# A change to a kernel

A Trainium2 kernel in raw Bass. Each change is traced through the code before it is run; then its result is given, and at the end why.

## The inputs

From the reference program:

~~~python
D_MODEL = 1024
BATCH = 1
SEQ = 2048
DEPTH = 1
D_MIX = D_MODEL
D_POOL = D_MIX // 2
D_SGU = D_MIX - D_POOL
POOL_WINDOWS = (2, 4, 8, 16)
N_POOL_GROUPS = len(POOL_WINDOWS)
POOL_GROUP = D_POOL // N_POOL_GROUPS
N_SGU_HEADS = 4
SGU_HEAD = D_SGU // N_SGU_HEADS
CHUNK = 128
SPLITS = (D_POOL, 2 * D_POOL, 2 * D_POOL + D_SGU, 2 * D_POOL + 2 * D_SGU)
D_IN_PROJ = 2 * D_POOL + 3 * D_SGU
DEEPNORM_ALPHA = (2.0 * DEPTH) ** 0.25
DEEPNORM_BETA = (8.0 * DEPTH) ** -0.25
LN_EPS = 1e-5
kernel_name = "hybrid_pool_sgu_deepnorm_adaln"
_drawn_inputs = setup_inputs
def setup_inputs(seed: int = 0) -> dict:
    key = jax.random.key(seed)
    ks = jax.random.split(key, 16)
    f32 = jnp.float32
    x = jax.random.normal(ks[0], (BATCH, SEQ, D_MODEL), f32)
    c = jax.random.normal(ks[1], (BATCH, D_MODEL), f32)
    w_ada = jax.random.normal(ks[2], (DEPTH, D_MODEL, 3 * D_MODEL), f32) * (0.5 * D_MODEL ** -0.5)
    b_ada = jax.random.normal(ks[3], (DEPTH, 3 * D_MODEL), f32) * 0.02
    w_in = jax.random.normal(ks[4], (DEPTH, D_MODEL, D_IN_PROJ), f32) * D_MODEL ** -0.5
    w_pool = jax.random.normal(ks[5], (DEPTH, N_POOL_GROUPS, POOL_GROUP, POOL_GROUP), f32) * POOL_GROUP ** -0.5
    pool_scale = 1.0 + 0.1 * jax.random.normal(ks[6], (DEPTH, D_POOL), f32)
    sgu_ln_g = 1.0 + 0.1 * jax.random.normal(ks[7], (DEPTH, N_SGU_HEADS, SGU_HEAD), f32)
    sgu_ln_b = 0.02 * jax.random.normal(ks[8], (DEPTH, N_SGU_HEADS, SGU_HEAD), f32)
    w_sgu = jax.random.normal(ks[9], (DEPTH, N_SGU_HEADS, CHUNK, CHUNK), f32) * CHUNK ** -0.5
    b_sgu = 1.0 + 0.1 * jax.random.normal(ks[10], (DEPTH, N_SGU_HEADS, CHUNK), f32)
    w_out = jax.random.normal(ks[11], (DEPTH, D_MIX, D_MODEL), f32) * (D_MIX ** -0.5 * DEEPNORM_BETA)
    ln_g = 1.0 + 0.1 * jax.random.normal(ks[12], (DEPTH, D_MODEL), f32)
    ln_b = 0.02 * jax.random.normal(ks[13], (DEPTH, D_MODEL), f32)
    return {"x": x, "c": c, "w_ada": w_ada, "b_ada": b_ada, "w_in": w_in,
            "w_pool": w_pool, "pool_scale": pool_scale, "sgu_ln_g": sgu_ln_g,
            "sgu_ln_b": sgu_ln_b, "w_sgu": w_sgu, "b_sgu": b_sgu, "w_out": w_out,
            "ln_g": ln_g, "ln_b": ln_b}
def setup_inputs(seed=0):
    import zlib
    import numpy as np
    out = dict(_drawn_inputs(seed))
    spreads = {}
    factors = {'b_ada': 8.0,
     'pool_scale': 8.0,
     'sgu_ln_g': 8.0,
     'sgu_ln_b': 64.0,
     'b_sgu': 8.0,
     'ln_b': 2.772}
    for name, (base, spread) in spreads.items():
        noise = np.random.default_rng([zlib.crc32(name.encode()), seed]).standard_normal(out[name].shape)
        drawn = base * np.exp(spread * noise) if base else spread * noise
        out[name] = __import__('jax').numpy.asarray(drawn.astype(out[name].dtype))
    for name, factor in factors.items():
        out[name] = (out[name] * factor).astype(out[name].dtype)
    return out
~~~

## The kernel

This version passes the check below. Parts that the changes do not touch are left out, as marked.

~~~python
from contextlib import ExitStack
import concourse.bass as bass
from concourse import mybir
ALU = mybir.AluOpType
ACT = mybir.ActivationFunctionType
F32 = mybir.dt.float32
F32R = mybir.dt.float32r
P = 128
T = 512
TILES = T // P
G = 4
WINDOWS = (2, 4, 8, 16)
HALO = 16
EPS = 1e-5
V_UNITS = 4
IN_UNITS = V_UNITS + 4 * G
OUT_UNITS = 8
UNITS = IN_UNITS + OUT_UNITS
F_SLOTS = 2
S_SLOTS = 4
AHEAD = 2
MOD_COLS = 16
GATE_UNITS = 8
POOL_AFTER = (7, 10, 14, 18)
SGU_AFTER = (8, 10, 14, 18)
X_STATS_IN = {10: 0, 11: 1, 14: 2, 15: 3}
X_NORM_IN = {11: 0, 14: 1, 15: 2, 18: 3}
GATE_LOADS_IN = {5: 16, 6: 17, 7: 18, 8: 19, 9: 20, 10: 21, 11: 22, 12: 23}
GATE_SUM_FROM = 9
M_SLOTS = 6
GATE_SLOTS = 4
PE_MODS = (0, 1)
DVE_MODS = tuple(m for m in range(MOD_COLS) if m not in PE_MODS)
WARM_UP = (22, 1, 3, 0, 4)
V_C, V_SHIFT, V_SCALE, V_PS, V_LG, V_ROWS = 0, 8, 16, 24, 28, 32
class Steps:
    def __init__(self, sem, per_chunk):
        self.sem, self.per_chunk, self.n = sem, per_chunk, per_chunk
    def begin(self, chunk):
        assert self.n == self.per_chunk
        self.chunk, self.n = chunk, 0
    def then(self, eng, instruction):
        self.n += 1
        instruction.then_inc(self.sem, 1)
        eng.wait_ge(self.sem, self.chunk * self.per_chunk + self.n)
def hybrid_layer(nc, x, w_units, mod_units, vectors, b_gate, ln_g, ln_b, sgu_b, b_sgu, w_pool, w_sgu, out):
    D = x.shape[1]
    KT = D // P
    HALF = D // 2
    CHUNKS = x.shape[0] // T
    ALPHA = 2.0 ** 0.25
    assert D == 1024 and KT == 8 and CHUNKS >= 3 and UNITS % S_SLOTS == 0
    x_tiles = x.rearrange("(c j p) d -> c j p d", j=TILES, p=P)
    out_tiles = out.rearrange("(c j p) d -> c j p d", j=TILES, p=P)
    with ExitStack() as ctx:
        def sb(name, shape, dt=F32):
            return ctx.enter_context(nc.sbuf_tensor(name, shape, dt))
        def sem(name):
            return ctx.enter_context(nc.semaphore(name))
        hH, hL = sb("h_high", [P, KT, T], F32R), sb("h_low", [P, KT, T], F32R)
        yH, yL = sb("y_high", [P, KT, T], F32R), sb("y_low", [P, KT, T], F32R)
        wF = sb("w_float", [P, F_SLOTS, 1024])
        wH, wL = sb("w_high", [P, S_SLOTS, 1024], F32R), sb("w_low", [P, S_SLOTS, 1024], F32R)
        xn = sb("x_norm", [P, TILES, D])
        z = sb("z", [P, TILES, D])
        lngB, lnbB, gateB = sb("ln_g_rows", [P, D]), sb("ln_b_rows", [P, D]), sb("gate_rows", [P, D])
# ... lines 67 to 70 left out
        E = sb("sgu_bias", [P, G, P])
        ident, ones = sb("identity", [P, P]), sb("ones", [P, P])
        X = sb("xa", [P, HALO + T])
        S = [sb("sum_a", [P, HALO + T]), sb("sum_b", [P, HALO + T])]
# ... lines 75 to 77 left out
        tanh = sb("tanh", [P, T])
# ... lines 79 to 91 left out
        zst, zmv = sb("z_stats", [P, TILES, 2, 6]), sb("z_mean_var", [P, TILES, 2])
        vst, vmv = sb("v_stats", [P, TILES, G, 6]), sb("v_mean_var", [P, TILES, G, 2])
        xve, xrs = sb("x_var_eps", [P, TILES]), sb("x_rstd", [P, TILES])
        xoff, zoff = sb("x_offset", [P, TILES]), sb("z_offset", [P, TILES])
        zve, zrs = sb("z_var_eps", [P, TILES]), sb("z_rstd", [P, TILES])
        vve, vrs = sb("v_var_eps", [P, TILES, G]), sb("v_rstd", [P, TILES, G])
        spare = sb("spare", [P, 1])
        macc = gv
        wtF, wpF, sgubB, wsN = gateB[:, 0:HALF], sgb, mixed, yP
        bsgu_row, bgate_row = ug[0:1, :], z[0:1, 0, :]
        A = ctx.enter_context(nc.psum_tensor("bank_a", [P, 4, T], F32))
        B = ctx.enter_context(nc.psum_tensor("bank_b", [P, 4, T], F32))
# ... lines 104 to 106 left out
        z_landed = [sem(f"z_landed{j}") for j in range(TILES)]
        z_stored = [sem(f"z_stored{j}") for j in range(TILES)]
# ... lines 109 to 111 left out
        x_rstd, v_rstd, z_rstd = sem("x_rstd_ready"), sem("v_rstd_ready"), sem("z_rstd_ready")
        w_high, w_low = sem("w_high_ready"), sem("w_low_ready")
        unit_done = sem("unit_done")
# ... lines 115 to 124 left out
        x_stats, x_ready, x_turned = sem("x_stats_ready"), sem("x_norm_ready"), sem("x_turned")
        h_high, h_low = sem("h_high_ready"), sem("h_low_ready")
# ... lines 127 to 133 left out
        yp_ready, yp_high, yp_low = sem("yp_ready"), sem("yp_high_ready"), sem("yp_low_ready")
        ys_mixed, ys_ready = sem("sgu_mixed"), sem("ys_ready")
        ys_high, ys_low = sem("ys_high_ready"), sem("ys_low_ready")
        z_added, z_stats, z_ready = sem("z_added"), sem("z_stats_ready"), sem("z_ready")
        tail_offset, tail_normed, tail_scaled = sem("tail_offset"), sem("tail_normed"), sem("tail_scaled")
        tail_added, tail_halves = sem("tail_added"), sem("tail_half_ready")
        pool_steps = Steps(sem("pool_steps"), sum(range(2, 2 + G)) + 2 * G)
        v_steps, x_steps = Steps(sem("v_steps"), 2 * TILES), Steps(sem("x_steps"), 2 * TILES)
        z_steps = [Steps(sem("z_first_half_steps"), TILES), Steps(sem("z_second_half_steps"), 4 * TILES)]
        def wait(eng, s, value):
            if not isinstance(value, int) or value > 0:
                eng.wait_ge(s, value)
        def run_chunks(eng, chunk):
            chunk(0, True, False)
            with eng.Fori(1, CHUNKS - 1) as c:
                chunk(c, False, False)
            chunk(CHUNKS - 1, False, True)
        def m_sem(m):
            return m % M_SLOTS if m < MOD_COLS else m % GATE_SLOTS
        def m_slot(m):
            n = m_sem(m)
            return z[:, n, :] if n < TILES else (lngB, lnbB)[n - TILES][:, :]
# ... lines 156 to 160 left out
        def _(sp):
            def load_w(c, n):
                wait(sp, w_low, c * UNITS + n - F_SLOTS + 1)
                sp.dma_start(wF[:, n % F_SLOTS, :], w_units[n % UNITS]).then_inc(w_landed[n % F_SLOTS], 16)
# ... lines 165 to 193 left out
                    sp.dma_start(bsgu_row, b_sgu).then_inc(small_landed, 16)
            def chunk(c, first, last):
                for n in range(UNITS):
                    if n + 2 * AHEAD < UNITS or not last:
                        load_w(c, n + 2 * AHEAD)
                    if first and n == 7:
                        sp.dma_start(lngB[:, :], ln_g.broadcast_to([P, D])).then_inc(rows_landed, 16)
                        sp.dma_start(lnbB[:, :], ln_b.broadcast_to([P, D])).then_inc(rows_landed, 16)
                    if first and n in GATE_LOADS_IN:
                        load_m(GATE_LOADS_IN[n])
                    if first and n == 16:
                        sp.wait_ge(gate_added, GATE_UNITS - GATE_SLOTS + 1)
                        sp.dma_start(bgate_row, b_gate).then_inc(bgate_landed, 16)
                    if not first and 2 <= n < 2 + TILES:
                        j = n - 2
                        sp.wait_ge(z_ready, (c - 1) * TILES + j + 1)
                        sp.dma_start(out_tiles[c - 1, j], z[:, j, :]).then_inc(z_stored[j], 16)
                    if not last and 6 <= n < 6 + TILES:
                        j = n - 6
                        sp.wait_ge(x_turned, (c + 1) * KT)
                        sp.dma_start(xn[:, j, :], x_tiles[c + 1, j]).then_inc(xn_landed[j], 16)
                    if 17 <= n < 17 + TILES:
                        j = n - 17
                        if first:
                            sp.wait_ge(gate_added, GATE_UNITS + 1)
                            sp.wait_ge(gate_summed, 2)
                        else:
                            sp.wait_ge(z_stored[j], c * 16)
                        sp.dma_start(z[:, j, :], x_tiles[c, j]).then_inc(z_landed[j], 16)
            run_chunks(sp, chunk)
            for j in range(2):
                sp.wait_ge(z_ready, (CHUNKS - 1) * TILES + j + 1)
                sp.dma_start(out_tiles[CHUNKS - 1, j], z[:, j, :]).then_inc(z_stored[j], 16)
            for half in range(2):
                cut = slice(half * HALF, (half + 1) * HALF)
                for j, ready in ((2, tail_added), (3, tail_halves)):
                    sp.wait_ge(ready, half + 1)
                    sp.dma_start(out_tiles[CHUNKS - 1, j][:, cut], z[:, j, cut]).then_inc(z_stored[j], 16)
            for j in range(TILES):
                sp.wait_ge(z_stored[j], (CHUNKS + (j >= 2)) * 16)
        @block.gpsimd
        def _(pool):
            nc.gpsimd.memset(ident[:, :], 0.0).then_inc(ident_zero, 1)
            nc.gpsimd.memset(ones[:, :], 1.0).then_inc(const_ready, 1)
            nc.gpsimd.memset(minus_half[:, :], -0.5).then_inc(const_ready, 1)
            nc.gpsimd.memset(halo[:, :, :], 0.0).then_inc(const_ready, 1)
            pool.wait_ge(ident_zero, 1)
            nc.gpsimd.affine_select(out=ident[:, :], in_=ident[:, :], compare_op=ALU.not_equal, fill=1.0, base=0,
                                    pattern=[[-1, P]], channel_multiplier=1).then_inc(const_ready, 1)
            def rstd(ready, var_eps, rstd_out, exponent):
                nc.gpsimd.tensor_tensor(rstd_out, var_eps, exponent, ALU.pow).then_inc(ready, 1)
            def x_rstds(c, j):
                pool.wait_ge(x_stats, c * TILES + j + 1)
                rstd(x_rstd, xve[:, j:j + 1], xrs[:, j:j + 1], minus_half[:, 0:1])
            pool.wait_ge(const_ready, 4)
            for j in range(TILES):
                x_rstds(0, j)
            for t in range(HALO):
                nc.gpsimd.memset(count_inv[:, t:t + 1], 1.0 / (t + 1)).then_inc(const_ready, 1)
            pool.wait_ge(wsgu_landed, 16)
            ws = wsN[:, :].rearrange("p (h s) -> p h s", h=G)
            nc.gpsimd.affine_select(out=ws, in_=ws, compare_op=ALU.is_ge, fill=0.0, base=0,
                                    pattern=[[0, G], [-1, P]], channel_multiplier=1).then_inc(mask_ready, 1)
            def z_rstds(c, j):
                pool.wait_ge(z_stats, c * TILES + j + 1)
                rstd(z_rstd, zve[:, j:j + 1], zrs[:, j:j + 1], minus_half[:, 0:1])
            def chunk(c, first, last):
                if not first:
                    for j in range(TILES):
                        z_rstds(c - 1, j)
                for j in range(TILES):
                    pool.wait_ge(v_stats, c * TILES + j + 1)
                    rstd(v_rstd, vve[:, j, :], vrs[:, j, :], minus_half[:, :])
                if not last:
                    for j in range(TILES):
                        x_rstds(c + 1, j)
                if first:
                    pool.wait_ge(bgate_landed, 16)
                    pool.wait_ge(gate_added, GATE_UNITS)
                    nc.gpsimd.tensor_tensor(gateB[0:1, :], gateB[0:1, :], bgate_row, ALU.add).then_inc(gate_added, 1)
            run_chunks(pool, chunk)
            def tail_offset_of(j):
                pool.wait_ge(z_rstd, (CHUNKS - 1) * TILES + j + 1)
                nc.gpsimd.tensor_scalar(zoff[:, j:j + 1], zmv[:, j, 0:1], zrs[:, j:j + 1], -1.0,
                                        ALU.mult, ALU.mult).then_inc(tail_offset, 1)
            def tail_scale(j, cut):
                pool.wait_ge(tail_normed, j)
                nc.gpsimd.tensor_tensor(z[:, j, cut], z[:, j, cut], lngB[:, cut], ALU.mult).then_inc(tail_scaled, 1)
            z_rstds(CHUNKS - 1, 0)
            z_rstds(CHUNKS - 1, 1)
            tail_offset_of(1)
            tail_scale(1, slice(0, D))
            z_rstds(CHUNKS - 1, 2)
            tail_offset_of(2)
            tail_scale(2, slice(0, HALF))
            z_rstds(CHUNKS - 1, 3)
            for half in range(2):
                cut = slice(half * HALF, (half + 1) * HALF)
                pool.wait_ge(tail_scaled, half + 2)
                nc.gpsimd.tensor_tensor(z[:, 2, cut], z[:, 2, cut], lnbB[:, cut], ALU.add).then_inc(tail_added, 1)
        @block.scalar
        def _(act):
            def split_high(c, n):
                wait(act, unit_done, c * UNITS + n - S_SLOTS + 1)
                act.wait_ge(w_landed[n % F_SLOTS], (c * (UNITS // F_SLOTS) + n // F_SLOTS + 1) * 16)
                nc.scalar.activation(wH[:, n % S_SLOTS, :], wF[:, n % F_SLOTS, :], ACT.Copy).then_inc(w_high, 1)
            def h_evacuate(c, k):
                act.wait_ge(x_turned, c * KT + k + 1)
                wait(act, h_low, c * KT + k - 1)
                bank = B[:, k % 3 if isinstance(c, int) and c == 0 else k % 4, :]
                shift, scale = modc[:, k // 2, k % 2:k % 2 + 1], modc[:, k // 2, 2 + k % 2:3 + k % 2]
                nc.scalar.activation(hF[k % 2], bank, ACT.Identity, bias=shift, scale=scale)
                nc.scalar.activation(hH[:, k, :], bank, ACT.Identity, bias=shift, scale=scale).then_inc(h_high, 1)
# ... lines 307 to 319 left out
            def small_weights():
                act.wait_ge(wt_turned, 1)
                nc.scalar.activation(wtF, B[:, 3, :], ACT.Copy).then_inc(wt_ready, 1)
                nc.scalar.activation(wt[:, :, 0, :], B[:, 3, :].rearrange("p (h t) -> p h t", h=G), ACT.Copy)\
                    .then_inc(small_high, 1)
                act.wait_ge(small_landed, 48)
                nc.scalar.activation(wpH[:, :, :].rearrange("p g d -> p (g d)"), wpF[:, :], ACT.Copy)\
                    .then_inc(small_high, 1)
            def sgu_bias():
                act.wait_ge(e_done, 1)
                nc.scalar.activation(E[:, :, :].rearrange("p h t -> p (h t)"), B[:, 3, :], ACT.Copy, scale=0.5)\
                    .then_inc(small_high, 1)
            def chunk(c, first, last):
                for n in range(UNITS):
                    if (n + AHEAD < UNITS or not last) and not (first and n + AHEAD < V_UNITS):
                        split_high(c, n + AHEAD)
                    if n == V_UNITS:
                        act.wait_ge(unit_done, c * UNITS + V_UNITS)
                        for j in range(TILES):
                            nc.scalar.activation(gv[:, j, :], A[:, j, :], ACT.Gelu).then_inc(v_gelu, 1)
                    g, step = (n - V_UNITS - 1) // 4, (n - V_UNITS - 1) % 4
                    if n > V_UNITS and g < G:
                        act.wait_ge(unit_done, c * UNITS + n)
                        if step == 0:
                            wait(act, pooled, c * G + g)
                            nc.scalar.activation(X[:, HALO:], B[:, 0, :], ACT.Copy).then_inc(xa_copied, 1)
                        if step == 1:
                            nc.scalar.activation(tanh[:, :], B[:, 1, :], ACT.Tanh, scale=0.5).then_inc(ga_tanh, 1)
                            act.wait_ge(pooled, c * G + g + 1)
                            nc.scalar.activation(pH[:, :], S[(g + 1) % 2][:, HALO:], ACT.Copy).then_inc(p_high, 1)
                        if step == 2:
                            wait(act, ys_mixed, c * G + g)
                            nc.scalar.activation(ug[:, :], B[:, 2, :], ACT.Gelu).then_inc(u_gelu, 1)
                        if step == 3:
                            act.wait_ge(ga_gated, c * G + g + 1)
                            nc.scalar.activation(tanh[:, :], B[:, 3, :], ACT.Tanh, scale=0.5).then_inc(gb_tanh, 1)
                    for g in range(G):
                        if n == POOL_AFTER[g] + 2:
                            act.wait_ge(yp_ready, c * G + g + 1)
                            nc.scalar.activation(yH[:, g, :], yP[:, :], ACT.Copy).then_inc(yp_high, 1)
                        if n == SGU_AFTER[g] + 2:
                            act.wait_ge(ys_ready, c * G + g + 1)
                            nc.scalar.activation(yH[:, G + g, :], mixed[:, :], ACT.Copy).then_inc(ys_high, 1)
                    if first and n == V_UNITS + 1:
                        small_weights()
                    if first and n == V_UNITS + 2:
                        sgu_bias()
                    if V_UNITS < n <= V_UNITS + 2:
                        for j in range(2 * (n - V_UNITS - 1), 2 * (n - V_UNITS)):
                            act.wait_ge(v_norm, c * TILES + j + 1)
                            nc.scalar.activation(vH[:, j, :], gv[:, j, :], ACT.Copy).then_inc(v_high, 1)
                    if first and n == IN_UNITS - 1:
                        act.wait_ge(gate_summed, 2)
                        for half, bank in enumerate((A[:, 0, :], B[:, 0, :])):
                            nc.scalar.activation(gateB[:, half * HALF:(half + 1) * HALF], bank, ACT.Copy)\
                                .then_inc(gate_ready, 1)
                    if not last and IN_UNITS <= n < IN_UNITS + 4:
                        for k in range(2 * (n - IN_UNITS), 2 * (n - IN_UNITS) + 2):
                            h_evacuate(c + 1, k)
            run_chunks(act, chunk)
            for j in (1, 2):
                act.wait_ge(tail_offset, j)
                nc.scalar.activation(z[:, j, :], z[:, j, :], ACT.Identity, bias=zoff[:, j:j + 1],
                                     scale=zrs[:, j:j + 1]).then_inc(tail_normed, 1)
        @block.vector
        def _(dve):
            vec = nc.vector
            def split_low(c, n):
                dve.wait_ge(w_high, c * UNITS + n + 1)
                vec.tensor_tensor(wL[:, n % S_SLOTS, :], wF[:, n % F_SLOTS, :],
                                  wH[:, n % S_SLOTS, :].bitcast(F32), ALU.subtract).then_inc(w_low, 1)
            def h_split(c, k):
                dve.wait_ge(h_high, c * KT + k + 1)
                vec.tensor_tensor(hL[:, k, :], hF[k % 2], hH[:, k, :].bitcast(F32), ALU.subtract).then_inc(h_low, 1)
            def aggregate(steps, out_stats, in_stats, last_stats):
                steps.then(dve, last_stats)
                vec.memset(spare[:, :], 0.0)
                for o, i in zip(out_stats, in_stats):
                    last = vec.bn_aggr(o, i)
                steps.then(dve, last)
# ... lines 400 to 478 left out
            def small_weights():
                dve.wait_ge(small_high, 2)
                vec.tensor_tensor(wt[:, :, 1, :], wtF.rearrange("p (h t) -> p h t", h=G),
                                  wt[:, :, 0, :].bitcast(F32), ALU.subtract)\
                    .then_inc(small_low, 1)
                vec.tensor_tensor(wpL[:, :, :].rearrange("p g d -> p (g d)"), wpF[:, :],
                                  wpH[:, :, :].rearrange("p g d -> p (g d)").bitcast(F32), ALU.subtract)\
                    .then_inc(small_low, 1)
# ... lines 487 to 541 left out
            def y_low(c, g, high, low, row, src):
                dve.wait_ge(high, c * G + g + 1)
                vec.tensor_tensor(yL[:, row, :], src[:, :], yH[:, row, :].bitcast(F32), ALU.subtract).then_inc(low, 1)
            def v_stats_of(c, j):
                dve.wait_ge(v_gelu, c * TILES + j + 1)
                for h in range(G):
                    last = vec.bn_stats(vst[:, j, h, :], gv[:, j, h * P:(h + 1) * P])
                aggregate(v_steps, [vmv[:, j, h, :] for h in range(G)], [vst[:, j, h, :] for h in range(G)], last)
                vec.tensor_scalar(vve[:, j, :], vmv[:, j, :, 1], EPS, None, ALU.add).then_inc(v_stats, 1)
            def v_norm_of(c, j):
                dve.wait_ge(v_rstd, c * TILES + j + 1)
                for h in range(G):
                    head = gv[:, j, h * P:(h + 1) * P]
                    last = vec.tensor_scalar(head, head, vmv[:, j, h, 0:1], vrs[:, j, h:h + 1], ALU.subtract, ALU.mult)
                last.then_inc(v_norm, 1)
            def v_low_of(c, j):
                dve.wait_ge(v_high, c * TILES + j + 1)
                vec.tensor_tensor(vL[:, j, :], gv[:, j, :], vH[:, j, :].bitcast(F32), ALU.subtract).then_inc(v_low, 1)
            def z_half(c, j, half, bank):
                cut = slice(half * HALF, (half + 1) * HALF)
                if half == 0:
                    dve.wait_ge(z_landed[j], (c + 1) * 16)
                product = vec.tensor_tensor(tanh[:, :], bank[:, j, :], gateB[:, cut], ALU.mult)
                product.then_inc(z_added, 1)
                dve.wait_ge(z_added, c * 2 * TILES + half * TILES + j + 1)
                z_steps[half].then(dve, vec.scalar_tensor_tensor(out=z[:, j, cut], in0=z[:, j, cut], scalar=ALPHA,
                                                                 in1=tanh[:, :], op0=ALU.mult, op1=ALU.add))
                stats = vec.bn_stats(zst[:, j, half, :], z[:, j, cut])
                if half:
                    aggregate(z_steps[1], [zmv[:, j, :]], [zst[:, j, :, :].rearrange("p a b -> p (a b)")], stats)
                    vec.tensor_scalar(zve[:, j:j + 1], zmv[:, j, 1:2], EPS, None, ALU.add).then_inc(z_stats, 1)
            def z_norm(c, j):
                dve.wait_ge(z_rstd, c * TILES + j + 1)
                z_steps[1].then(dve, vec.scalar_tensor_tensor(out=z[:, j, :], in0=z[:, j, :], scalar=zmv[:, j, 0:1],
                                                              in1=lngB[:, :], op0=ALU.subtract, op1=ALU.mult))
                vec.scalar_tensor_tensor(out=z[:, j, :], in0=z[:, j, :], scalar=zrs[:, j:j + 1], in1=lnbB[:, :],
                                         op0=ALU.mult, op1=ALU.add).then_inc(z_ready, 1)
            def chunk(c, first, last):
                for steps in (pool_steps, v_steps, z_steps[0]):
                    steps.begin(c)
                if not first:
                    z_steps[1].begin(c - 1)
                if not last:
                    x_steps.begin(c + 1)
                for n in range(UNITS):
                    if (n + AHEAD < UNITS or not last) and not (first and n + AHEAD < V_UNITS):
                        split_low(c, n + AHEAD)
                    if not first and n < TILES + 1:
                        if n < TILES:
                            if n == 0:
                                dve.wait_ge(unit_done, c * UNITS)
                            z_half(c - 1, n, 1, B)
                        if n > 0:
                            z_norm(c - 1, n - 1)
                    if n == V_UNITS:
# ... lines 597 to 612 left out
                    for g in range(G):
# ... lines 614 to 617 left out
                        if n == SGU_AFTER[g] + 2:
                            dve.wait_ge(ys_mixed, c * G + g + 1)
                            dve.wait_ge(gb_gated, c * G + g + 1)
                            vec.tensor_tensor(mixed[:, :], mixed[:, :], sgb[:, :], ALU.mult).then_inc(ys_ready, 1)
                        if n == POOL_AFTER[g] + 2:
                            y_low(c, g, yp_high, yp_low, g, yP)
                        if n == SGU_AFTER[g] + 2:
                            y_low(c, g, ys_high, ys_low, G + g, mixed)
                    if n == V_UNITS + 1:
                        v_norm_of(c, 1)
                        v_stats_of(c, 2)
                        v_low_of(c, 0)
# ... lines 630 to 645 left out
                    if n >= IN_UNITS + 4:
                        j = n - IN_UNITS - 4
                        if j == 0:
                            if first:
                                dve.wait_ge(gate_ready, 2)
                                dve.wait_ge(rows_landed, 32)
                            dve.wait_ge(unit_done, c * UNITS + IN_UNITS + 4)
                        z_half(c, j, 0, A)
            run_chunks(dve, chunk)
            z_steps[1].begin(CHUNKS - 1)
            for j in range(TILES):
                dve.wait_ge(unit_done, CHUNKS * UNITS - TILES + j + 1)
                z_half(CHUNKS - 1, j, 1, B)
                if j == 1:
                    z_norm(CHUNKS - 1, 0)
                if j == 2:
                    dve.wait_ge(tail_scaled, 1)
                    vec.tensor_tensor(z[:, 1, :], z[:, 1, :], lnbB[:, :], ALU.add).then_inc(z_ready, 1)
            dve.wait_ge(tail_normed, 2)
            dve.wait_ge(tail_scaled, 2)
            vec.tensor_tensor(z[:, 2, HALF:], z[:, 2, HALF:], lngB[:, HALF:], ALU.mult).then_inc(tail_scaled, 1)
            dve.wait_ge(z_rstd, CHUNKS * TILES)
            for half in range(2):
                cut = slice(half * HALF, (half + 1) * HALF)
                zh = z[:, TILES - 1, cut]
                z_steps[1].then(dve, vec.scalar_tensor_tensor(out=zh, in0=zh, scalar=zmv[:, TILES - 1, 0:1],
                                                              in1=lngB[:, cut], op0=ALU.subtract, op1=ALU.mult))
                vec.scalar_tensor_tensor(out=zh, in0=zh, scalar=zrs[:, TILES - 1:TILES], in1=lnbB[:, cut],
                                         op0=ALU.mult, op1=ALU.add).then_inc(tail_halves, 1)
        @block.tensor
        def _(pe):
            mm = nc.tensor.matmul
            def product(bank, wh, wl, mh, ml, start, stop, passes=(0, 1, 2)):
                for n in passes:
                    last = mm(bank, wl if n == 2 else wh, ml if n == 1 else mh, start=start and n == 0,
                              stop=stop and n == 2)
                return last
            def token_unit(s, q, tiles, banks, actH, actL, j_order=range(TILES), parts=(0, 1),
                           passes=(0, 1, 2)):
                for j in j_order:
                    cut = slice(j * P, (j + 1) * P)
                    for a in parts:
                        k, row = tiles[a], slice(a * T, (a + 1) * T)
                        last = product(banks[:, j, :], actH[:, k, cut], actL[:, k, cut], wH[:, s, row], wL[:, s, row],
                                       start=(q == 0 and a == 0), stop=(q == 3 and a == 1), passes=passes)
                return last
# ... lines 692 to 699 left out
            def turn_x(c, k, bank):
                for j in range(TILES):
                    last = turn(c, k, bank, j)
                last.then_inc(x_turned, 1)
# ... lines 704 to 729 left out
            def sgu_bias():
                pe.wait_ge(small_landed, 48)
                pe.wait_ge(wt_ready, 1)
                pe.wait_ge(small_high, 1)
                for h in range(G):
                    cut = slice(h * P, (h + 1) * P)
                    mm(B[:, 3, cut], sgubB[:, cut], wtF[:, cut], start=True, stop=False)
                    last = mm(B[:, 3, cut], ones[0:1, :], bsgu_row[:, cut], start=False, stop=True)
                last.then_inc(e_done, 1)
# ... lines 739 to 759 left out
            for j in range(TILES):
# ... lines 761 to 763 left out
                for k in range(3):
                    last = turn(0, k, k, j)
                    if j == TILES - 1:
                        last.then_inc(x_turned, 1)
                if j in PE_MODS:
                    mod_own(j)
                warm(WARM_UP[j + 1])
            def more_h(ks):
                for k in ks:
                    pe.wait_ge(h_high, k - 2)
                    turn_x(0, k, k % 3)
            banks_of_group = ((0, xa_copied), (1, ga_gated), (2, u_gelu), (3, gb_gated))
            def chunk(c, first, last):
                for n in range(UNITS):
                    s = n % S_SLOTS
                    if not (last and n >= IN_UNITS + 4):
                        pe.wait_ge(w_low, c * UNITS + n + 1)
                    if n < V_UNITS:
                        if n == 0:
                            wait(pe, z_added, c * 2 * TILES - TILES)
                        tiles = (2 * n, 2 * n + 1)
                        if first:
                            for part in range(2):
                                if n == 0:
                                    if part == 1:
                                        mod_columns(1)
                                    pe.wait_ge(h_high, part + 1)
                                    token_unit(s, n, tiles, A, hH, hL, parts=(part,), passes=(0, 1))
                                    more_h((3 + part,))
# ... lines 793 to 807 left out
                    elif n < IN_UNITS:
# ... lines 809 to 828 left out
                        if first and n == IN_UNITS - 2:
                            pe.wait_ge(gate_added, GATE_UNITS + 1)
                            pe.wait_ge(yp_ready, G - 1)
                            pe.wait_ge(xa_copied, G)
                            for half, bank in enumerate((A[:, 0, :], B[:, 0, :])):
                                cut = slice(half * HALF, (half + 1) * HALF)
                                mm(bank, ones[:, :], gateB[:, cut], start=True, stop=True).then_inc(gate_summed, 1)
                    else:
                        half, q = (n - IN_UNITS) // 4, (n - IN_UNITS) % 4
                        if first and n == IN_UNITS:
                            pe.wait_ge(gate_ready, 2)
                        if half == 0 and not last:
                            for k in (2 * q, 2 * q + 1):
                                if q == 0:
                                    pe.wait_ge(x_ready, (c + 2) * TILES)
                                if k < 4:
                                    pe.wait_ge(banks_of_group[k][1], (c + 1) * G)
                                else:
                                    pe.wait_ge(h_high, (c + 1) * KT + k - 3)
                                turn_x(c + 1, k, k % 4)
                        if half == 0:
                            if q == 0:
                                pe.wait_ge(yp_ready, (c + 1) * G)
                                pe.wait_ge(ys_mixed, (c + 1) * G)
                            pe.wait_ge(yp_low, c * G + q + 1)
                            pe.wait_ge(ys_low, c * G + q + 1)
                        elif q == 0:
                            if last:
                                for _, freed in banks_of_group:
                                    pe.wait_ge(freed, (c + 1) * G)
                            else:
                                pe.wait_ge(h_high, (c + 2) * KT)
                        if last and half:
                            j = q
                            for i in range(4):
                                if j == 0:
                                    pe.wait_ge(w_low, c * UNITS + IN_UNITS + 4 + i + 1)
                                done = token_unit((IN_UNITS + 4 + i) % S_SLOTS, i, (i, G + i), B, yH, yL, (j,))
                            done.then_inc(unit_done, 1)
                        else:
                            token_unit(s, q, (q, G + q), A if half == 0 else B, yH, yL).then_inc(unit_done, 1)
            run_chunks(pe, chunk)
    return nc
def kernel(x, c, w_ada, b_ada, w_in, w_pool, pool_scale, sgu_ln_g, sgu_ln_b, w_sgu, b_sgu, w_out, ln_g, ln_b):
# ... lines 873 to 877 left out
    kt, half = d // P, d // 2
# ... lines 879 to 881 left out
    def by_rows(blocks):
        return np.ascontiguousarray(np.transpose(blocks, (1, 0, 2))).reshape(P, -1)
# ... lines 884 to 911 left out
    handles = [nc.dram_tensor("in_" + name, a.shape, mybir.dt.from_np(a.dtype), kind="ExternalInput").ap()
               for name, a in arrays.items()]
    out = nc.dram_tensor("out", x[0].shape, F32, kind="ExternalOutput").ap()
# ... lines 915 to 918 left out
~~~

## The check

Each version is built for the chip and then run in the instruction-level simulator with its race detector on. The run must end, and the outputs must be finite and agree with the reference within bounds. A version can fail by a data race, a semaphore race, a deadlock, NaN or inf, wrong values, a read of memory that it has not written, or a refusal by the build. The simulator fills memory that was never written with NaN and refuses most reads of bytes that still belong to an earlier tile. The race detector takes semaphore waits and drains, with what follows from them, as order. Queue order serves between TensorE's matmuls and transposes, except in the row-tile case below; on another engine it does not order a compute instruction's write after an earlier compute instruction's read, whatever the distance. It also counts as data races, when nothing orders them, two engines on one PSUM bank and 32-partition quadrant, reads included; two matmuls from different row tiles of one tiling mode into one bank and quadrant; and two Pool instructions in which different Q7 cores both read or both write the same 16 partitions, the cores being counted from each operand's start partition. A wait on an engine's compute instruction covers its earlier compute instructions. Most reads of SBUF or PSUM bytes last written under another tensor's name are refused, padding included.

## Change 1, to the kernel above

~~~diff
--- before.py
+++ after.py
@@ -23,6 +23,11 @@
 GATE_UNITS = 8
 POOL_AFTER = (7, 10, 14, 18)
 SGU_AFTER = (8, 10, 14, 18)
+LAST_SPLITS_IN = {18: (20,), 19: (21, 22), 20: (23, 24, 25, 26, 27)}
+LAST_ORDER = ((0, 0, (0, 1, 2)), (1, 0, (0, 1, 2)), (0, 0, (3,)), (1, 0, (3,)), (0, 1, (0, 1, 2, 3)),
+              (1, 1, (0, 1, 2, 3)), (2, 0, (0, 1, 2, 3)), (2, 1, (0, 1, 2, 3)), (3, 0, (0, 1, 2, 3)))
+LAST_DONE = ((0, 0), (1, 0), (0, 1), (1, 1), (2, 0), (2, 1), (3, 0), (3, 1), (3, 2))
+QUARTER = 256
 X_STATS_IN = {10: 0, 11: 1, 14: 2, 15: 3}
 X_NORM_IN = {11: 0, 14: 1, 15: 2, 18: 3}
 GATE_LOADS_IN = {5: 16, 6: 17, 7: 18, 8: 19, 9: 20, 10: 21, 11: 22, 12: 23}
@@ -97,6 +102,9 @@
         vve, vrs = sb("v_var_eps", [P, TILES, G]), sb("v_rstd", [P, TILES, G])
         spare = sb("spare", [P, 1])
         macc = gv
+        lastH, lastL = [t[:, :, :].rearrange("p k t -> p (k t)").rearrange("p (s n) -> p s n", n=1024)
+                        for t in (hH, hL)]
+        lst = sb("last_stats", [P, 4, 6])
         wtF, wpF, sgubB, wsN = gateB[:, 0:HALF], sgb, mixed, yP
         bsgu_row, bgate_row = ug[0:1, :], z[0:1, 0, :]
         A = ctx.enter_context(nc.psum_tensor("bank_a", [P, 4, T], F32))
@@ -135,8 +143,9 @@
         ys_mixed, ys_ready = sem("sgu_mixed"), sem("ys_ready")
         ys_high, ys_low = sem("ys_high_ready"), sem("ys_low_ready")
         z_added, z_stats, z_ready = sem("z_added"), sem("z_stats_ready"), sem("z_ready")
-        tail_offset, tail_normed, tail_scaled = sem("tail_offset"), sem("tail_normed"), sem("tail_scaled")
-        tail_added, tail_halves = sem("tail_added"), sem("tail_half_ready")
+        last_landed = [sem(f"last_w_landed{i}") for i in range(4)]
+        last_high, last_low, last_done = sem("last_w_high"), sem("last_w_low"), sem("last_block_done")
+        tail_halves, tail_steps = sem("tail_half_ready"), Steps(sem("tail_steps"), 0)
         pool_steps = Steps(sem("pool_steps"), sum(range(2, 2 + G)) + 2 * G)
         v_steps, x_steps = Steps(sem("v_steps"), 2 * TILES), Steps(sem("x_steps"), 2 * TILES)
         z_steps = [Steps(sem("z_first_half_steps"), TILES), Steps(sem("z_second_half_steps"), 4 * TILES)]
@@ -194,8 +203,11 @@
                     sp.dma_start(bsgu_row, b_sgu).then_inc(small_landed, 16)
             def chunk(c, first, last):
                 for n in range(UNITS):
-                    if n + 2 * AHEAD < UNITS or not last:
+                    if n + 2 * AHEAD < IN_UNITS + 4 or not last:
                         load_w(c, n + 2 * AHEAD)
+                    if last and 6 <= n < 6 + 4:
+                        sp.wait_ge(x_turned, CHUNKS * KT)
+                        sp.dma_start(xn[:, n - 6, :], w_units[IN_UNITS + 4 + n - 6]).then_inc(last_landed[n - 6], 16)
                     if first and n == 7:
                         sp.dma_start(lngB[:, :], ln_g.broadcast_to([P, D])).then_inc(rows_landed, 16)
                         sp.dma_start(lnbB[:, :], ln_b.broadcast_to([P, D])).then_inc(rows_landed, 16)
@@ -221,16 +233,16 @@
                             sp.wait_ge(z_stored[j], c * 16)
                         sp.dma_start(z[:, j, :], x_tiles[c, j]).then_inc(z_landed[j], 16)
             run_chunks(sp, chunk)
-            for j in range(2):
+            for j in range(TILES - 1):
                 sp.wait_ge(z_ready, (CHUNKS - 1) * TILES + j + 1)
                 sp.dma_start(out_tiles[CHUNKS - 1, j], z[:, j, :]).then_inc(z_stored[j], 16)
             for half in range(2):
                 cut = slice(half * HALF, (half + 1) * HALF)
-                for j, ready in ((2, tail_added), (3, tail_halves)):
-                    sp.wait_ge(ready, half + 1)
-                    sp.dma_start(out_tiles[CHUNKS - 1, j][:, cut], z[:, j, cut]).then_inc(z_stored[j], 16)
+                sp.wait_ge(tail_halves, half + 1)
+                sp.dma_start(out_tiles[CHUNKS - 1, TILES - 1][:, cut], z[:, TILES - 1, cut])\
+                    .then_inc(z_stored[TILES - 1], 16)
             for j in range(TILES):
-                sp.wait_ge(z_stored[j], (CHUNKS + (j >= 2)) * 16)
+                sp.wait_ge(z_stored[j], (CHUNKS + (j == TILES - 1)) * 16)
         @block.gpsimd
         def _(pool):
             nc.gpsimd.memset(ident[:, :], 0.0).then_inc(ident_zero, 1)
@@ -272,25 +284,8 @@
                     pool.wait_ge(gate_added, GATE_UNITS)
                     nc.gpsimd.tensor_tensor(gateB[0:1, :], gateB[0:1, :], bgate_row, ALU.add).then_inc(gate_added, 1)
             run_chunks(pool, chunk)
-            def tail_offset_of(j):
-                pool.wait_ge(z_rstd, (CHUNKS - 1) * TILES + j + 1)
-                nc.gpsimd.tensor_scalar(zoff[:, j:j + 1], zmv[:, j, 0:1], zrs[:, j:j + 1], -1.0,
-                                        ALU.mult, ALU.mult).then_inc(tail_offset, 1)
-            def tail_scale(j, cut):
-                pool.wait_ge(tail_normed, j)
-                nc.gpsimd.tensor_tensor(z[:, j, cut], z[:, j, cut], lngB[:, cut], ALU.mult).then_inc(tail_scaled, 1)
-            z_rstds(CHUNKS - 1, 0)
-            z_rstds(CHUNKS - 1, 1)
-            tail_offset_of(1)
-            tail_scale(1, slice(0, D))
-            z_rstds(CHUNKS - 1, 2)
-            tail_offset_of(2)
-            tail_scale(2, slice(0, HALF))
-            z_rstds(CHUNKS - 1, 3)
-            for half in range(2):
-                cut = slice(half * HALF, (half + 1) * HALF)
-                pool.wait_ge(tail_scaled, half + 2)
-                nc.gpsimd.tensor_tensor(z[:, 2, cut], z[:, 2, cut], lnbB[:, cut], ALU.add).then_inc(tail_added, 1)
+            for j in range(TILES):
+                z_rstds(CHUNKS - 1, j)
         @block.scalar
         def _(act):
             def split_high(c, n):
@@ -330,8 +325,8 @@
                 nc.scalar.activation(E[:, :, :].rearrange("p h t -> p (h t)"), B[:, 3, :], ACT.Copy, scale=0.5)\
                     .then_inc(small_high, 1)
             def chunk(c, first, last):
-                for n in range(UNITS):
-                    if (n + AHEAD < UNITS or not last) and not (first and n + AHEAD < V_UNITS):
+                for n in range(IN_UNITS + 1 if last else UNITS):
+                    if not (last and n in LAST_SPLITS_IN) and not (first and n + AHEAD < V_UNITS):
                         split_high(c, n + AHEAD)
                     if n == V_UNITS:
                         act.wait_ge(unit_done, c * UNITS + V_UNITS)
@@ -364,6 +359,14 @@
                         small_weights()
                     if first and n == V_UNITS + 2:
                         sgu_bias()
+                    if last and n in LAST_SPLITS_IN:
+                        for unit in LAST_SPLITS_IN[n]:
+                            if unit < IN_UNITS + 4:
+                                split_high(c, unit)
+                            else:
+                                i = unit - IN_UNITS - 4
+                                act.wait_ge(last_landed[i], 16)
+                                nc.scalar.activation(lastH[:, i, :], xn[:, i, :], ACT.Copy).then_inc(last_high, 1)
                     if V_UNITS < n <= V_UNITS + 2:
                         for j in range(2 * (n - V_UNITS - 1), 2 * (n - V_UNITS)):
                             act.wait_ge(v_norm, c * TILES + j + 1)
@@ -377,10 +380,6 @@
                         for k in range(2 * (n - IN_UNITS), 2 * (n - IN_UNITS) + 2):
                             h_evacuate(c + 1, k)
             run_chunks(act, chunk)
-            for j in (1, 2):
-                act.wait_ge(tail_offset, j)
-                nc.scalar.activation(z[:, j, :], z[:, j, :], ACT.Identity, bias=zoff[:, j:j + 1],
-                                     scale=zrs[:, j:j + 1]).then_inc(tail_normed, 1)
         @block.vector
         def _(dve):
             vec = nc.vector
@@ -557,13 +556,13 @@
             def v_low_of(c, j):
                 dve.wait_ge(v_high, c * TILES + j + 1)
                 vec.tensor_tensor(vL[:, j, :], gv[:, j, :], vH[:, j, :].bitcast(F32), ALU.subtract).then_inc(v_low, 1)
-            def z_half(c, j, half, bank):
+            def z_half(c, j, half, bank, nth):
                 cut = slice(half * HALF, (half + 1) * HALF)
                 if half == 0:
                     dve.wait_ge(z_landed[j], (c + 1) * 16)
                 product = vec.tensor_tensor(tanh[:, :], bank[:, j, :], gateB[:, cut], ALU.mult)
                 product.then_inc(z_added, 1)
-                dve.wait_ge(z_added, c * 2 * TILES + half * TILES + j + 1)
+                dve.wait_ge(z_added, c * 2 * TILES + nth + 1)
                 z_steps[half].then(dve, vec.scalar_tensor_tensor(out=z[:, j, cut], in0=z[:, j, cut], scalar=ALPHA,
                                                                  in1=tanh[:, :], op0=ALU.mult, op1=ALU.add))
                 stats = vec.bn_stats(zst[:, j, half, :], z[:, j, cut])
@@ -583,14 +582,14 @@
                     z_steps[1].begin(c - 1)
                 if not last:
                     x_steps.begin(c + 1)
-                for n in range(UNITS):
-                    if (n + AHEAD < UNITS or not last) and not (first and n + AHEAD < V_UNITS):
+                for n in range(IN_UNITS + 1 if last else UNITS):
+                    if not (last and n in LAST_SPLITS_IN) and not (first and n + AHEAD < V_UNITS):
                         split_low(c, n + AHEAD)
                     if not first and n < TILES + 1:
                         if n < TILES:
                             if n == 0:
                                 dve.wait_ge(unit_done, c * UNITS)
-                            z_half(c - 1, n, 1, B)
+                            z_half(c - 1, n, 1, B, TILES + n)
                         if n > 0:
                             z_norm(c - 1, n - 1)
                     if n == V_UNITS:
@@ -623,6 +622,15 @@
                             y_low(c, g, yp_high, yp_low, g, yP)
                         if n == SGU_AFTER[g] + 2:
                             y_low(c, g, ys_high, ys_low, G + g, mixed)
+                    if last and n in LAST_SPLITS_IN:
+                        for unit in LAST_SPLITS_IN[n]:
+                            if unit < IN_UNITS + 4:
+                                split_low(c, unit)
+                            else:
+                                i = unit - IN_UNITS - 4
+                                dve.wait_ge(last_high, i + 1)
+                                vec.tensor_tensor(lastL[:, i, :], xn[:, i, :], lastH[:, i, :].bitcast(F32),
+                                                  ALU.subtract).then_inc(last_low, 1)
                     if n == V_UNITS + 1:
                         v_norm_of(c, 1)
                         v_stats_of(c, 2)
@@ -650,27 +658,36 @@
                                 dve.wait_ge(gate_ready, 2)
                                 dve.wait_ge(rows_landed, 32)
                             dve.wait_ge(unit_done, c * UNITS + IN_UNITS + 4)
-                        z_half(c, j, 0, A)
+                        z_half(c, j, 0, A, j)
             run_chunks(dve, chunk)
             z_steps[1].begin(CHUNKS - 1)
-            for j in range(TILES):
-                dve.wait_ge(unit_done, CHUNKS * UNITS - TILES + j + 1)
-                z_half(CHUNKS - 1, j, 1, B)
-                if j == 1:
-                    z_norm(CHUNKS - 1, 0)
-                if j == 2:
-                    dve.wait_ge(tail_scaled, 1)
-                    vec.tensor_tensor(z[:, 1, :], z[:, 1, :], lnbB[:, :], ALU.add).then_inc(z_ready, 1)
-            dve.wait_ge(tail_normed, 2)
-            dve.wait_ge(tail_scaled, 2)
-            vec.tensor_tensor(z[:, 2, HALF:], z[:, 2, HALF:], lngB[:, HALF:], ALU.mult).then_inc(tail_scaled, 1)
-            dve.wait_ge(z_rstd, CHUNKS * TILES)
+            tail_steps.begin(0)
+            for nth, (j, half) in enumerate(LAST_DONE[:-3]):
+                dve.wait_ge(last_done, nth + 1)
+                z_half(CHUNKS - 1, j, half, (A, B)[half], nth)
+                if (j, half) in ((1, 1), (2, 0), (2, 1)):
+                    z_norm(CHUNKS - 1, {(1, 1): 0, (2, 0): 1, (2, 1): 2}[(j, half)])
+            j = TILES - 1
+            dve.wait_ge(z_landed[j], CHUNKS * 16)
+            for nth in range(len(LAST_DONE) - 3, len(LAST_DONE)):
+                piece = nth - (len(LAST_DONE) - 3)
+                lo, hi = ((0, HALF), (HALF, HALF + QUARTER), (HALF + QUARTER, D))[piece]
+                dve.wait_ge(last_done, nth + 1)
+                bank = (A[:, j, :], B[:, j, 0:QUARTER], A[:, 0, 0:QUARTER])[piece]
+                tail_steps.then(dve, vec.tensor_tensor(tanh[:, 0:hi - lo], bank, gateB[:, lo:hi], ALU.mult))
+                tail_steps.then(dve, vec.scalar_tensor_tensor(out=z[:, j, lo:hi], in0=z[:, j, lo:hi], scalar=ALPHA,
+                                                              in1=tanh[:, 0:hi - lo], op0=ALU.mult, op1=ALU.add))
+                for at in range(lo, hi, QUARTER):
+                    stats = vec.bn_stats(lst[:, at // QUARTER, :], z[:, j, at:at + QUARTER])
+            aggregate(tail_steps, [zmv[:, j, :]], [lst[:, :, :].rearrange("p a b -> p (a b)")], stats)
+            vec.tensor_scalar(zve[:, j:j + 1], zmv[:, j, 1:2], EPS, None, ALU.add).then_inc(z_stats, 1)
             for half in range(2):
                 cut = slice(half * HALF, (half + 1) * HALF)
-                zh = z[:, TILES - 1, cut]
-                z_steps[1].then(dve, vec.scalar_tensor_tensor(out=zh, in0=zh, scalar=zmv[:, TILES - 1, 0:1],
+                zh = z[:, j, cut]
+                tail_steps.then(dve, vec.scalar_tensor_tensor(out=zh, in0=zh, scalar=zmv[:, j, 0:1],
                                                               in1=lngB[:, cut], op0=ALU.subtract, op1=ALU.mult))
-                vec.scalar_tensor_tensor(out=zh, in0=zh, scalar=zrs[:, TILES - 1:TILES], in1=lnbB[:, cut],
+                dve.wait_ge(z_rstd, CHUNKS * TILES)
+                vec.scalar_tensor_tensor(out=zh, in0=zh, scalar=zrs[:, j:j + 1], in1=lnbB[:, cut],
                                          op0=ALU.mult, op1=ALU.add).then_inc(tail_halves, 1)
         @block.tensor
         def _(pe):
@@ -773,11 +790,40 @@
                     pe.wait_ge(h_high, k - 2)
                     turn_x(0, k, k % 3)
             banks_of_group = ((0, xa_copied), (1, ga_gated), (2, u_gelu), (3, gb_gated))
+            def last_block(j, half, i, bank, lo=0, hi=T):
+                s = (IN_UNITS + i) % S_SLOTS
+                high, low = (wH[:, s, :], wL[:, s, :]) if half == 0 else (lastH[:, i, :], lastL[:, i, :])
+                cut = slice(j * P, (j + 1) * P)
+                for a, k in enumerate((i, G + i)):
+                    row = slice(a * T + lo, a * T + hi)
+                    done = product(bank, yH[:, k, cut], yL[:, k, cut], high[:, row], low[:, row],
+                                   start=(i == 0 and a == 0), stop=(i == 3 and a == 1))
+                return done
+            def last_products(c):
+                pe.wait_ge(yp_ready, (c + 1) * G)
+                pe.wait_ge(ys_mixed, (c + 1) * G)
+                for _, freed in banks_of_group:
+                    pe.wait_ge(freed, (c + 1) * G)
+                for j, half, parts in LAST_ORDER:
+                    for i in parts:
+                        if half == 0 and j == 0:
+                            pe.wait_ge(yp_low, c * G + i + 1)
+                            pe.wait_ge(ys_low, c * G + i + 1)
+                            pe.wait_ge(w_low, c * UNITS + IN_UNITS + i + 1)
+                        if half == 1 and j == 0:
+                            pe.wait_ge(last_low, i + 1)
+                        done = last_block(j, half, i, (A, B)[half][:, j, :])
+                    if parts[-1] == 3:
+                        done.then_inc(last_done, 1)
+                pe.wait_ge(z_added, c * 2 * TILES + 1)
+                for lo, bank in ((0, B[:, TILES - 1, 0:QUARTER]), (QUARTER, A[:, 0, 0:QUARTER])):
+                    for i in range(4):
+                        done = last_block(TILES - 1, 1, i, bank, lo, lo + QUARTER)
+                    done.then_inc(last_done, 1)
             def chunk(c, first, last):
-                for n in range(UNITS):
+                for n in range(IN_UNITS if last else UNITS):
                     s = n % S_SLOTS
-                    if not (last and n >= IN_UNITS + 4):
-                        pe.wait_ge(w_low, c * UNITS + n + 1)
+                    pe.wait_ge(w_low, c * UNITS + n + 1)
                     if n < V_UNITS:
                         if n == 0:
                             wait(pe, z_added, c * 2 * TILES - TILES)
@@ -837,7 +883,7 @@
                         half, q = (n - IN_UNITS) // 4, (n - IN_UNITS) % 4
                         if first and n == IN_UNITS:
                             pe.wait_ge(gate_ready, 2)
-                        if half == 0 and not last:
+                        if half == 0:
                             for k in (2 * q, 2 * q + 1):
                                 if q == 0:
                                     pe.wait_ge(x_ready, (c + 2) * TILES)
@@ -853,20 +899,10 @@
                             pe.wait_ge(yp_low, c * G + q + 1)
                             pe.wait_ge(ys_low, c * G + q + 1)
                         elif q == 0:
-                            if last:
-                                for _, freed in banks_of_group:
-                                    pe.wait_ge(freed, (c + 1) * G)
-                            else:
-                                pe.wait_ge(h_high, (c + 2) * KT)
-                        if last and half:
-                            j = q
-                            for i in range(4):
-                                if j == 0:
-                                    pe.wait_ge(w_low, c * UNITS + IN_UNITS + 4 + i + 1)
-                                done = token_unit((IN_UNITS + 4 + i) % S_SLOTS, i, (i, G + i), B, yH, yL, (j,))
-                            done.then_inc(unit_done, 1)
-                        else:
-                            token_unit(s, q, (q, G + q), A if half == 0 else B, yH, yL).then_inc(unit_done, 1)
+                            pe.wait_ge(h_high, (c + 2) * KT)
+                        token_unit(s, q, (q, G + q), A if half == 0 else B, yH, yL).then_inc(unit_done, 1)
+                if last:
+                    last_products(c)
             run_chunks(pe, chunk)
     return nc
 def kernel(x, c, w_ada, b_ada, w_in, w_pool, pool_scale, sgu_ln_g, sgu_ln_b, w_sgu, b_sgu, w_out, ln_g, ln_b):
~~~

### Trace

1. The hunks, in order.
- Constants: `LAST_SPLITS_IN`, `LAST_ORDER`, `LAST_DONE`, `QUARTER`.
- Buffers: `lastH`/`lastL` are views of `hH`/`hL`; `lst` is a new [P, 4, 6].
- Semaphores: four `tail_*` names go; `last_landed[4]`, `last_high`, `last_low`, `last_done`, `tail_steps` come.
- SP: the last chunk loads units up to 23 into `wF`, units 24-27 into `xn`; the final stores are three whole tiles and two halves of tile 3.
- Pool: the tail is only `z_rstds`.
- ACT and DVE: in the last chunk n stops at 20, with splits moved to the end of n = 18, 19, 20; the ACT tail is gone.
- `z_half` takes `nth` for the `z_added` count.
- DVE tail: six `z_half`, three `z_norm`, tile 3 in three pieces.
- PE: `last_block` and `last_products` replace units 20-27 of the last chunk.

2. Views. `hH` is [P, 8, 512], 4096 elements per partition, so the view is [P, 4, 1024], still F32R and still the tensor `h_high`. Both matmul operands are F32R (`yH`, `lastH`). DVE reads `lastH[:, i, :].bitcast(F32)`, the form used for `wpH`. `lst` costs 96 bytes; the total cannot be formed from the printed lines.

3. SP loads. `n + 2 * AHEAD < IN_UNITS + 4` gives n+4 ≤ 23, so unit 23 is loaded at SP n=19. Its wait is `w_low` ≥ c*28+22, units 0..21, which DVE reaches at its n=19. Unit 22 needs unit 20's low part, made at DVE n=18. At n=6..9, `sp.wait_ge(x_turned, CHUNKS * KT)` guards `xn`. The last chunk's eight turns are issued in the previous chunk's half 0, so the count is reached and the PE reads of `xn` are over. `x_norm_of` and `x_stats_of` are left out; no printed reader of `xn` follows for that chunk except the new splits.

4. ACT splits. At n=17 the head splits unit 19. Then n=18 gives 20, n=19 gives 21 and 22, n=20 gives 23 and 24..27. `w_high` therefore counts units 0..23 without a gap. Unit 22 waits `unit_done` ≥ c*28+19, which ACT has already waited for at n=19; unit 23 waits c*28+20, as does n=20 itself. PE units 18 and 19 need `w_low` of units 18 and 19, produced at n=16 and 17, so no circle forms.

5. Does writing `lastH` overrun a reader of `hH`? ACT writes it after `unit_done` ≥ c*28+20, and PE unit 19 is the last reader of `hH` and `hL`; a wait on that matmul covers earlier ones. DVE writes `lastL` after `dve.wait_ge(last_high, i + 1)`, which follows that same ACT wait. The `xn` bytes are ordered for ACT by `last_landed[i]` ≥ 16, and for DVE through `last_high`. DVE's old reads of `hH` in `h_split` precede `h_low`; the PE wait for it is among left-out lines, but the PE products consume `hL`.

6. Early loop end. The last groups sit at n=20: step 3 of g=3 is (20-5)%4=3, and `POOL_AFTER[3]+2 = SGU_AFTER[3]+2 = 20`. Range 21 includes them. `pooling`, `mix` and `y_pool` calls are partly left out; the printed conditions put none of these calls of the last chunk later than 20. DVE at n=19 waits for `w_high` of 22, issued at ACT n=19, which needs nothing from DVE n=20.

7. PE `last_products`. First it waits on `yp_ready`, `ys_mixed` and all four `banks_of_group` at (c+1)*G, the same guards that the removed half-0 and half-1 code had for A and B. `LAST_ORDER` begins with j=0 for each half, so waits for `yp_low`, `ys_low`, `w_low` c*28+20+i+1 and `last_low` i+1 come before any use; later tiles follow in the queue. The slots (20+i)%4 = 0..3 hold units 20..23, and nothing overwrites them because 24..27 live in `lastH`/`lastL`.

8. Two groups are open at once: A bank 0 parts 0-2, then A bank 1 parts 0-2, then part 3 of each. The Trainium skill's PSUM page says a `first_mm` clears only its own bank on the written quadrants. Banks 0 and 1 differ, so the partial sums survive. `start` is at i=0, a=0 and `stop` at i=3, a=1; inside `product` they apply at pass 0 and pass 2.

9. `last_done`: parts ending in 3 are (0,0), (1,0), (0,1), (1,1), (2,0), (2,1), (3,0), seven increments, plus two quarter blocks: nine. `LAST_DONE` lists those in that order, and DVE waits nth+1.

10. Does the second quarter in `A[:, 0, 0:QUARTER]` collide with DVE's read of A bank 0? `pe.wait_ge(z_added, c * 2 * TILES + 1)` precedes it. `z_added` is c*8 after the previous chunk's half 1, done at n=0..3; the next increment is the tail's nth=0 product, which reads `A[:, 0, :]`. That product needs only `last_done` ≥ 1, so the PE wait is satisfiable. B bank 3 was freed by `gb_gated`, and DVE has no later read of it before `last_done` 8.

11. Step counters. `z_steps[1].begin(CHUNKS - 1)` asserts n == 16: four tiles times 3+1 in the last chunk's n=0..4. Tail use is 12, with no later `begin`. `z_steps[0]` was begun for the last chunk and serves three steps. `tail_steps` starts with per_chunk 0 and n 0, so the assert holds and waits are plain counts. `z_added` waits c*8+1..c*8+6 match six products. In the other chunks nth is j, or TILES+n, which equals the removed formula.

12. Same-engine hazards on DVE. `tanh` is rewritten by each product. The preceding read is waited by `z_steps` or `tail_steps`; the first tail product follows `dve.wait_ge(gb_gated, c * G + g + 1)` at n=20. `bn_stats` reads of `z` precede the in-place normalisation: `aggregate` waits on the last one, covering earlier ones. `zst[:, j, 0]` is written in the half-0 call and read after the half-1 wait.

13. Tile 3. Pieces are 512, 256 and 256 wide, matching `gateB[:, lo:hi]`, the banks and `tanh[:, 0:hi - lo]`. `bn_stats` fills `lst` 0,1, then 2, then 3, all of equal count 256, before `bn_aggr` reads 24 values. The columns in `last_block` are a*512+lo, so output columns 512..767 and 768..1023 are right.

14. Pool and SP at the end. `z_stats` rises in tile order 0,1,2,3; `z_norm` j waits c*4+j+1, and tile 3 waits CHUNKS*4. Pool's `zrs[:, 3]` write follows `z_stats`, which covers DVE's old reads. `z_ready` gains three, for stores 0..2; `tail_halves` gains two. `z_stored` ends at CHUNKS*16, and (CHUNKS+1)*16 for tile 3, equal to the waits. No removed semaphore is still named in the printed lines.

15. No fault is found. The riskiest access is ACT's write of `lastH` over `hH`, closed by the `unit_done` wait of c*28+20; next is the reuse of A bank 0, closed by the `z_added` wait. The remaining doubt lies in left-out lines. The forecast is that the version passes.

Verdict before the run: it passes the check (chance of passing: 88 in 100).

### Result

The version passed the check. It also gave the right result on a Trainium2 chip.

## Why change 1 passed

A near version failed with a data race:

~~~text
PsumBankConflict: PSUM bank conflict (core 0): DVE READ(bank_b) and the earlier PE WRITE(bank_b) both use PSUM bank 7, partitions 0-31, and nothing orders them: the earlier instruction is PE instruction #3088 and engine DVE is only synchronized with PE instructions through #3069.
Prior Instruction I-5813 :  PE Matmult out=[dt.float32@bank_b_set+1792:[[2048, 128], [1, 256]]] in=[dt.float32r@h_high_set+3328:[[4096, 128], [1, 256]], dt.float32r@y_high_set+1920:[[4096, 128], [1, 128]]] start_tensor_calc=False stop_tensor_calc=False tile_size=(128, 128) tile_position=(0, 0) 
[cut]
~~~

From that version to this one:

~~~diff
--- before.py
+++ after.py
@@ -674,5 +674,5 @@
                 lo, hi = ((0, HALF), (HALF, HALF + QUARTER), (HALF + QUARTER, D))[piece]
                 dve.wait_ge(last_done, nth + 1)
-                bank = (A[:, j, :], B[:, j, 0:QUARTER], B[:, j, QUARTER:])[piece]
+                bank = (A[:, j, :], B[:, j, 0:QUARTER], A[:, 0, 0:QUARTER])[piece]
                 tail_steps.then(dve, vec.tensor_tensor(tanh[:, 0:hi - lo], bank, gateB[:, lo:hi], ALU.mult))
                 tail_steps.then(dve, vec.scalar_tensor_tensor(out=z[:, j, lo:hi], in0=z[:, j, lo:hi], scalar=ALPHA,
@@ -791,9 +791,8 @@
                     turn_x(0, k, k % 3)
             banks_of_group = ((0, xa_copied), (1, ga_gated), (2, u_gelu), (3, gb_gated))
-            def last_block(j, half, i, lo=0, hi=T):
+            def last_block(j, half, i, bank, lo=0, hi=T):
                 s = (IN_UNITS + i) % S_SLOTS
                 high, low = (wH[:, s, :], wL[:, s, :]) if half == 0 else (lastH[:, i, :], lastL[:, i, :])
                 cut = slice(j * P, (j + 1) * P)
-                bank = (A, B)[half][:, j, lo:hi]
                 for a, k in enumerate((i, G + i)):
                     row = slice(a * T + lo, a * T + hi)
@@ -814,10 +813,11 @@
                         if half == 1 and j == 0:
                             pe.wait_ge(last_low, i + 1)
-                        done = last_block(j, half, i)
+                        done = last_block(j, half, i, (A, B)[half][:, j, :])
                     if parts[-1] == 3:
                         done.then_inc(last_done, 1)
-                for lo in (0, QUARTER):
+                pe.wait_ge(z_added, c * 2 * TILES + 1)
+                for lo, bank in ((0, B[:, TILES - 1, 0:QUARTER]), (QUARTER, A[:, 0, 0:QUARTER])):
                     for i in range(4):
-                        done = last_block(TILES - 1, 1, i, lo, lo + QUARTER)
+                        done = last_block(TILES - 1, 1, i, bank, lo, lo + QUARTER)
                     done.then_inc(last_done, 1)
             def chunk(c, first, last):
~~~

The tightest place is tile 3's second output half, made in two blocks of 256 columns so that DVE can start on the first while PE makes the second. In the near version both lay in B bank 3: DVE read `B[:, j, 0:QUARTER]` after `last_done` 8 while PE wrote `B[:, j, QUARTER:]`.

The message names that pair: bank 7 is B bank 3, and output offset 1792 is 3·512 + 256. The operand offsets fit too: 3328 = 3·1024 + 256 on `h_high`, and 1920 = 3·512 + 3·128 on `y_high`. DVE was synchronized only through PE #3069, and the write is #3088.

Disjoint columns do not help. The check counts two engines on one bank and quadrant, and the PSUM page says the same of the chip. That version was not run on a chip.

Here the second block goes to `A[:, 0, 0:QUARTER]`, in both the PE tuple and the DVE `bank` tuple. Before it stands `pe.wait_ge(z_added, c * 2 * TILES + 1)`. `z_added` is 8c after the previous chunk; the next increment is the tail's first product, which is the only tail read of A bank 0's earlier sums. From `last_products` it needs only `last_done` 1; its other wait, `z_landed[0]`, is filled by SP's load at n = 17, which waits for none of these blocks, so no circle forms. DVE reads the new block after `last_done` 9.

The trace in hindsight. The forecast was right. Step 10 decided it: it asked whether the second quarter in A bank 0 meets DVE's read, and closed that with the `z_added` wait, recounted as 8c + 1. It did not say why the block left B bank 3; the near run supplies that.

One step is inexact: step 10 says that the product needs only `last_done` ≥ 1, but `z_half` with `half == 0` first waits for `z_landed[j]` too. SP's load fills that count without the tail blocks, so the step's conclusion stands. 

Recounted: nine `last_done` increments (seven plus two), 12 tail steps on `z_steps[1]`, and final `z_stored` counts of 16·CHUNKS and, for tile 3, 16·(CHUNKS + 1).

Steps 3, 5 and 6 rested partly on left-out lines (`x_norm_of`, `x_stats_of`, the PE wait for `h_low`, the calls at n = 20). The pass settles those doubts for the simulator, as it does the space that step 2 could not total; the correct chip run is evidence of its own.

To carry over. When one PSUM bank's output is cut into blocks so that VectorE reads one while TensorE writes the next, check that the blocks lie in different banks or in different 32-partition quadrants, and that a wait on the last reader of a reused bank stands before its first new write.
